# A change to a kernel

A Trainium2 kernel in raw Bass. Each change is traced through the code before it is run; then its result is given, and at the end why.

## The inputs

From the reference program:

~~~python
D_MODEL = 1024
BATCH = 1
SEQ = 1024
DEPTH = 1
DEC_BATCH = 8
DEC_SEQ = 1
PAST_LEN = 4096
PAGE_SIZE = 128
N_GROUPS = 4
W_GRP = D_MODEL // N_GROUPS
HEAD_DIM = 64
H_A = W_GRP // HEAD_DIM
H_C = W_GRP // HEAD_DIM
H_M = 4
HEAD_DIM_M = W_GRP // H_M
G_B = 4
GB_DIM = W_GRP // G_B
CHUNK = 128
QBLK = 128
C_PAIRS = ((128, 1), (512, 4), (2048, 16))
C_WIN = 2048
N_MEM = 256
N_BUCKETS = 32
MAX_DIST = 2048
CONV_W = 3
D_FF = ((8 * D_MODEL // 3 + 127) // 128) * 128
FORGET_BIAS_MEAN = 2.0
EPS = 1e-6
NEG = -1e30
PROJ_WIDTHS = (W_GRP, W_GRP, W_GRP, H_A, W_GRP, W_GRP, W_GRP, W_GRP, W_GRP, W_GRP)
D_IN = sum(PROJ_WIDTHS)
kernel_name = 'hybrid_fox_sgu_dilated_mem_decoder_step'
_drawn_inputs = setup_inputs
def setup_inputs(seed: int = 0) -> dict:
    key = jax.random.key(seed)
    ks = iter(jax.random.split(key, 40))
    def nrm(shape, scale=1.0):
        return scale * jax.random.normal(next(ks), shape, jnp.float32)
    n_pages = PAST_LEN // PAGE_SIZE
    n_used = DEC_BATCH * n_pages
    n_pool = n_used + (n_used + 3) // 4
    cw = min(C_WIN, PAST_LEN)
    page_table = jax.random.permutation(next(ks), n_pool)[:n_used].reshape(DEC_BATCH, n_pages).astype(jnp.int32)
    return {
        'x_prompt': nrm((BATCH, SEQ, D_MODEL)),
        'x_sample': nrm((DEC_BATCH, DEC_SEQ, D_MODEL)),
        'mem_prompt': nrm((BATCH, N_MEM, D_MODEL)),
        'cache_a_k': nrm((DEPTH, n_pool, PAGE_SIZE, H_A, HEAD_DIM)),
        'cache_a_v': nrm((DEPTH, n_pool, PAGE_SIZE, H_A, HEAD_DIM)),
        'cache_a_logf': jax.nn.log_sigmoid(FORGET_BIAS_MEAN + nrm((DEPTH, n_pool, PAGE_SIZE, H_A))),
        'cache_c_k': nrm((DEPTH, DEC_BATCH, cw, H_C, HEAD_DIM)),
        'cache_c_v': nrm((DEPTH, DEC_BATCH, cw, H_C, HEAD_DIM)),
        'cache_mem_k': nrm((DEPTH, DEC_BATCH, N_MEM, H_M, HEAD_DIM_M)),
        'cache_mem_v': nrm((DEPTH, DEC_BATCH, N_MEM, H_M, HEAD_DIM_M)),
        'state_ffn_conv': nrm((DEPTH, DEC_BATCH, CONV_W - 1, 2 * D_FF)),
        'page_table': page_table,
        'norm_mix': 1.0 + nrm((DEPTH, D_MODEL), 0.02),
        'w_in': nrm((DEPTH, D_MODEL, D_IN), D_MODEL ** -0.5),
        'b_forget': FORGET_BIAS_MEAN + nrm((DEPTH, H_A), 0.5),
        'qk_gain': 1.0 + nrm((DEPTH, 6, HEAD_DIM), 0.02),
        'w_spatial': nrm((DEPTH, G_B, CHUNK, CHUNK), CHUNK ** -0.5),
        'b_spatial': 1.0 + nrm((DEPTH, G_B, CHUNK), 0.1),
        'rel_bias': nrm((N_BUCKETS, H_C), 0.1),
        'norm_mem': 1.0 + nrm((DEPTH, D_MODEL), 0.02),
        'w_mem_kv': nrm((DEPTH, D_MODEL, 2 * W_GRP), D_MODEL ** -0.5),
        'norm_out': 1.0 + nrm((DEPTH, D_MODEL), 0.02),
        'w_out': nrm((DEPTH, D_MODEL, D_MODEL), D_MODEL ** -0.5),
        'norm_ffn': 1.0 + nrm((DEPTH, D_MODEL), 0.02),
        'w_up': nrm((DEPTH, D_MODEL, 2 * D_FF), D_MODEL ** -0.5),
        'conv_w': nrm((DEPTH, CONV_W, 2 * D_FF), CONV_W ** -0.5),
        'conv_b': nrm((DEPTH, 2 * D_FF), 0.02),
        'w_down': nrm((DEPTH, D_FF, D_MODEL), D_FF ** -0.5),
    }
def setup_inputs(seed=0):
    import zlib
    import numpy as np
    out = dict(_drawn_inputs(seed))
    spreads = {}
    factors = {'norm_mix': 2.825,
     'norm_mem': 2.837,
     'norm_out': 3.573,
     'norm_ffn': 2.936,
     'conv_b': 5.106}
    for name, (base, spread) in spreads.items():
        noise = np.random.default_rng([zlib.crc32(name.encode()), seed]).standard_normal(out[name].shape)
        drawn = base * np.exp(spread * noise) if base else spread * noise
        out[name] = jnp.asarray(drawn.astype(out[name].dtype))
    for name, factor in factors.items():
        out[name] = (out[name] * factor).astype(out[name].dtype)
    return out
~~~

## The kernel

This version passes the check below. Parts that the changes do not touch are left out, as marked.

~~~python
import math
import numpy as np
import concourse.bass as bass
from concourse import mybir
from concourse.alu_op_type import AluOpType as ALU
from contextlib import ExitStack
P = 128
DM, SEQ, NSAMP, NMEM = 1024, 1024, 8, 256
COLS = NSAMP + SEQ
KC = DM // P
NT = SEQ // P
WG, HD, NH = 256, 64, 4
DFF = 2816
FT = DFF // P
NGRP = FT // 2
# ... lines 16 to 71 left out
def build(nc, t):
# ... lines 73 to 77 left out
    with ctx:
# ... lines 79 to 144 left out
        rc, o2 = at("rc", [P, 2, 2], f32, o2)
# ... lines 146 to 168 left out
        qb, o = at("qb", [P, 8, WG], f32, o)
# ... lines 170 to 190 left out
        uhi, o6 = at("uhi", [P, 2, KC, 256], f32r, o6); ulo, o6 = at("ulo", [P, 2, KC, 256], f32r, o6)
# ... lines 192 to 194 left out
        fst, o6 = at("fst", [P, 2, DM], f32, o6)
        ahi, o6 = at("ahi", [P, 2, 2, COLS], f32r, o6); alo, o6 = at("alo", [P, 2, 2, COLS], f32r, o6)
        assert o6 <= x2off, (o6, x2off)
        ps = ctx.enter_context(nc.psum_tensor("ps", [P, 8, 512], f32))
# ... lines 199 to 219 left out
        def S(name):
            if name not in sems:
                sems[name] = ctx.enter_context(nc.semaphore(name))
            return sems[name]
# ... lines 224 to 243 left out
        def xwhere(i):
            c0, w = ((516, NMEM), (0, 516), (516, 516))[i // 8]
            return slice(c0, c0 + w), w, i % 8, 1 if i < 8 else 0
# ... lines 247 to 293 left out
        def load_pages(sp, pool, seq, group, slot, pages=range(4), dst=ring, sem="ring_ld"):
# ... lines 295 to 298 left out
        def ck_rows(cache, c, b0):
            if c == 0:
                v = cache[0, b0:b0 + 4, 1920:2048]
            elif c == 1:
# ... lines 303 to 390 left out
        def _(sp):
# ... lines 392 to 417 left out
            def outputs(k):
# ... lines 419 to 421 left out
                r = slice(tt * P, (tt + 1) * P)
# ... lines 423 to 452 left out
            for u, k in enumerate(units):
# ... lines 454 to 475 left out
                if k == (0, 4):
# ... lines 477 to 479 left out
                    sp.dma_start(qb[:, :, :], bass.AP(scr_qs.tensor, scr_qs[0].offset, [[0, P], [1, 8 * WG]]))\
# ... lines 481 to 515 left out
            for g in range(STEPS):
# ... lines 517 to 540 left out
                if g == 33:
                    sp.wait_ge(S("k_used"), NKA)
                    sp.wait_ge(S("qs_dram"), 48)
                    sp.dma_start(qb[:, :, :], bass.AP(scr_qs.tensor, scr_qs[1].offset, [[0, P], [1, 8 * WG]])).then_inc(S("qb_ld"), 16)
                if g - 1 in CMK_AT and CMK_AT[g - 1] + 4 < NCM:
                    k_load(NKA + 4 + CMK_AT[g - 1])
                if g == 46:
                    sp.wait_ge(S("k_used"), NKA + 6)
                    sp.dma_start(qb[:, :, :], bass.AP(scr_qs.tensor, scr_qs[2].offset, [[0, P], [1, 8 * WG]])).then_inc(S("qb_ld"), 16)
# ... lines 550 to 567 left out
            for h in range(NH):
                c = slice(h * HD, (h + 1) * HD)
# ... lines 570 to 585 left out
            for d in range(2, KC):
                if d >= 4:
                    sp.wait_ge(S("wo_split"), d - 1)
                    sp.dma_start(wost[d % 2][:, :, :], t["w_outL"][DORD[d]]).then_inc(S(f"wo_ld{d % 2}"), 16)
                if d < 6:
                    sp.dma_start(fst0[:, d - 2], upL[0, (d - 2) // 2, d % 2]).then_inc(S("f0_ld"), 16)
            sp.wait_ge(S("wo_split"), KC)
            def f_piece(i, src):
                sp.dma_start(fst[:, i % 2], src).then_inc(S(f"f_ld{i % 2}"), 16)
            for p in range(4, 8):
                if p >= 6:
                    sp.wait_ge(S("f_split"), p - 1)
# ... lines 598 to 611 stand in the diff
            for d in range(KC - 1):
                sp.wait_ge(S("f_free"), 4 + 12 * (NGRP - 1) + d + 1)
                sp.dma_start(t["o_yT"][:, d, :], x2[:, d, :]).then_inc(S("out"), 16)
            for ch in range(3):
                sp.wait_ge(S("last_add"), ch + 1)
                cs = slice(ch * CH, (ch + 1) * CH)
                sp.dma_start(t["o_yT"][:, KC - 1, cs], x2[:, KC - 1, cs]).then_inc(S("out"), 16)
            sp.wait_ge(S("out"), 16 * (1 + 1 + 1 + KC - 1 + 3))
        class PassTargets:
            def __init__(self, eng):
                self.eng, self.cur = eng, {}
            def wait(self, name, c):
                if c > self.cur.get(name, 0):
                    self.cur[name] = c
                    self.eng.wait_ge(S(name), c)
# ... lines 627 to 646 left out
        OPART = (slice(0, NSAMP + 3 * P), slice(NSAMP + 3 * P, NSAMP + 6 * P), slice(NSAMP + 6 * P, COLS))
# ... lines 648 to 652 left out
        def _(pe):
# ... lines 654 to 685 left out
            def page_sums():
                pe.wait_ge(S("lsuf"), 1)
                pe.wait_ge(S("lft_cp"), 2)
                for i in range(2):
                    v = slice(i * 512, (i + 1) * 512)
# ... lines 691 to 721 left out
            for u, k in enumerate(units):
# ... lines 723 to 735 left out
                elif bank[k] in (2, 3):
                    pe.wait_ge(S("rtab"), 4)
                c0 = 0 if tt == "S" else (516 + tt * P if b == 5 else NSAMP + tt * P)
                for kc in range(KC):
# ... lines 740 to 754 left out
                    elif kc == KC - 1:
# ... lines 756 to 927 left out
            def product(par, lhs_hi, lhs_lo, rhs_hi, rhs_lo, nk, before=None):
                for n in range(nk):
# ... lines 930 to 933 left out
                    for ch in range(3):
                        out = ps[:, 3 * par + ch, 0:CH]
                        cs = slice(ch * CH, (ch + 1) * CH)
# ... lines 937 to 971 left out
            for n, kc in enumerate(DORD):
                for ch in range(3):
                    out = ps[:, 3 + ch, 0:CH]
                    cs = slice(ch * CH, (ch + 1) * CH)
# ... lines 976 to 988 left out
            def up(k, before=None):
                half, j = k % 2, k // 2
                return product(k % 2, lambda kc: uhi[:, half, kc, j * P:(j + 1) * P],
                               lambda kc: ulo[:, half, kc, j * P:(j + 1) * P],
                               lambda kc: hhi[:, kc, :], lambda kc: hlo[:, kc, :], KC, before)
            def down(d, gp):
                return product(d % 2, lambda f: dhi[:, f, d * P:(d + 1) * P], lambda f: dlo[:, f, d * P:(d + 1) * P],
                               lambda f: ahi[:, gp, f, :], lambda f: alo[:, gp, f, :], 2)
            for k in range(4):
                pe.wait_ge(S("f_split"), 4)
                if k == 0:
                    pe.wait_ge(S("x2_add"), 7)
                elif k == 1:
                    pe.wait_ge(S("x2_add"), 8)
                else:
                    pe.wait_ge(S("f_free"), k - 1)
# ... lines 1005 to 1020 stand in the diff
                product(d % 2, lambda f: dlast_hi[:, f, d * P:(d + 1) * P], lambda f: dlast_lo[:, f, d * P:(d + 1) * P],
                        lambda f: ahi[:, 0, f, :], lambda f: alo[:, 0, f, :], 2).then_inc(S("f_pe"), 1)
            d = slice((KC - 1) * P, KC * P)
            pe.wait_ge(S("f_free"), 4 + 12 * (NGRP - 1) + KC - 2)
            for ch in range(3):
                out, cs = ps[:, 3 + ch, 0:CH], slice(ch * CH, (ch + 1) * CH)
                for f in range(2):
                    pe.matmul(out, dlast_hi[:, f, d], ahi[:, 0, f, cs], start=(f == 0), stop=False)
                    pe.matmul(out, dlast_hi[:, f, d], alo[:, 0, f, cs], start=False, stop=False)
                    m = pe.matmul(out, dlast_lo[:, f, d], ahi[:, 0, f, cs], start=False, stop=(f == 1))
                m.then_inc(S("last_pe"), 1)
        def ffn_waits(e, G):
            def w(name, base, per):
                e.wait_ge(S(name), base + per * (G - 1) if G else base - min(per, 4))
            return w
        @block.scalar
        def _(act):
            def split_hi(q):
# ... lines 1039 to 1042 left out
                act.activation(whi[:, q % NW, 0:w], wst[:, q % 4, 0:w], ACT.Copy).then_inc(S("w_hi"), 1)
            def x_hi(i):
# ... lines 1045 to 1048 left out
                act.activation(hhi[:, kc, c], xslot(i), ACT.Copy, scale=gain[:, g, kc:kc + 1]).then_inc(S("x_hi"), 1)
# ... lines 1050 to 1074 left out
            def second_half():
                for i in range(2 * KC, 3 * KC):
                    x_hi(i)
                    x_square(i)
                    if i in (19, 20):
                        act.wait_ge(S("lft_pe"), 4 * (i - 18))
                        act.activation(lft[:, i - 19].rearrange("p h c -> p (h c)"), ps[:, 4 + i - 19, :], ACT.Copy)\
                            .then_inc(S("lft_cp"), 1)
                act.wait_ge(S("lsuf"), 1)
            def bias_copies():
                act.wait_ge(S("rdram"), 32)
                for i in range(2):
                    act.wait_ge(S("lft_pe"), 8 + i + 1)
                    for b4 in range(4):
                        v = ps[:, 4 + i, :].rearrange("p (h b g) -> p b g h", h=NH, b=4)[:, b4]
                        m = act.activation(biasA[:, 4 * i + b4], v, ACT.Copy)
                    m.then_inc(S("lft_cp"), 1)
            for u, k in enumerate(units):
# ... lines 1093 to 1103 left out
                if b in COPY or b == 2:
                    if tt != "S":
                        wait_zo_free(act, k)
                    elif b == 1:
                        act.wait_ge(S("zs_norm"), 1)
                if b in COPY:
# ... lines 1110 to 1112 left out
                    m = act.activation(dst[:, c0:c0 + w], z[:, c0:c0 + w], ACT.Copy, scale=rx)
                if b == 2:
                    m = act.activation(dst[:, 0:512], z[:, :], ACT.Gelu_apprx_tanh, scale=rx)
                if b in NORM:
# ... lines 1117 to 1119 left out
                    m = act.activation(sq[0:r, NI[k] % 2, 0:nh * HD], z[:, c0:c0 + nh * HD], ACT.Square, scale=rx)
# ... lines 1121 to 1131 left out
                if k == (2, 4):
                    act.wait_ge(S("csum_pe"), 2)
                    act.activation(crow[:, 0, :], ps[0:32, 7, 64:64 + P], ACT.Copy).then_inc(S("crow"), 1)
                    act.activation(crow[:, 2, :], ones[0:32, :], ACT.Copy, scale=0.0).then_inc(S("crow"), 1)
# ... lines 1136 to 1139 left out
            def hi(H, piece):
                T_.wait("p_tp", PN[(H, piece)])
                i, p = int(piece[1]), H % 2
                if not two(H):
                    for a in range(2):
                        r0 = a * HD
                        if piece[0] == "q":
                            m = act.activation((q1c if i else qhl)[0:HD, p, a * 512:(a + 1) * 512], ps[r0:r0 + HD, 3, 0:512], ACT.Copy,
                                               scale=gcol(H, r0))
                        else:
                            c, z = slice(a * NMEM, (a + 1) * NMEM), ps[r0:r0 + HD, 3, 0:NMEM]
                            act.activation(khh[HD:P, p, c], z, ACT.Copy)
                            m = act.activation(khh[0:HD, p, c], z, ACT.Copy)
                    m.then_inc(S("p_hi"), 1)
                    return
                c, r0 = slice(i * 512, i * 512 + 512), p * HD
                if piece[0] == "q":
                    z = ps[r0:r0 + HD, 3 if H else FIRST[piece], 0:512]
                    act.activation(qhl[0:HD, p, c], z, ACT.Copy, scale=gcol(H, r0))
                    m = act.activation(q1c[0:HD, p, c], z, ACT.Copy, scale=gcol(H, r0))
                else:
                    z = ps[r0:r0 + HD, 3 if H else FIRST[piece], 0:512]
                    act.activation(khh[HD:P, p, c], z, ACT.Copy)
                    m = act.activation(khh[0:HD, p, c], z, ACT.Copy)
                m.then_inc(S("p_hi"), 1)
            def ex(g):
# ... lines 1166 to 1169 left out
                if two(g // NT):
                    m = act.activation(lg[:, g % 2, 0:W], lg[:, g % 2, 0:W], ACT.Exp, scale=-1.0, bias=nm[:, g % 2, 0:1])
                else:
                    for a in range(2):
                        c = slice(a * NMEM, (a + 1) * NMEM)
                        m = act.activation(lg[:, g % 2, c], SBANK(g % 2)[:, c], ACT.Exp, bias=nm[:, g % 2, 1 + a:2 + a])
                m.then_inc(S("s_exp"), 1)
            def eva(g):
# ... lines 1178 to 1180 left out
                act.activation(pts[:, g % 2, 0:nb, :].rearrange("p b c -> p (b c)"), ps[:, 4, 0:nb * P],
                               ACT.Copy).then_inc(S("s_eva"), 1)
            def set_copy(n, k):
# ... lines 1184 to 1186 left out
                act.activation(mkd[:, n, :], ps[:, 7, 0:WG], ACT.Copy).then_inc(S("acc_cp"), 1)
# ... lines 1188 to 1205 left out
            def w_out_hi(d):
# ... lines 1207 to 1209 left out
                act.activation(wohi[:, d % 2], wost[d % 2][:, :, :], ACT.Copy).then_inc(S("wo_hi"), 1)
            def turn_hi(x):
                r = NSAMP if XT[x] == "S" else P
                act.wait_ge(S("ot_pe"), x + 1)
                act.activation(ocols(hhi, x), OBANK(x, r), ACT.Copy).then_inc(S("o_hi"), 1)
# ... lines 1215 to 1274 left out
            def up_hi(i, src):
                half, q4 = i // 2, i % 2
                act.activation(uhi[:, half, 4 * q4:4 * q4 + 4, :].rearrange("p k c -> p (k c)"), src, ACT.Copy)\
                    .then_inc(S("f_hi"), 1)
# ... lines 1279 to 1290 left out
            for n, kc in enumerate(DORD):
# ... lines 1292 to 1294 left out
                act.activation(hhi[:, kc, :], x2[:, kc, :], ACT.Copy, scale=gain[:, 3, kc:kc + 1]).then_inc(S("h2_hi"), 1)
# ... lines 1296 to 1299 left out
            act.activation(rstd_bc[:, 0:NSAMP], ps[:, 6, 0:NSAMP], ACT.Sqrt, scale=1.0 / DM, bias=epsc[:, 0:1])                .then_inc(S("ms_cp"), 1)
            act.activation(rstd_bc[:, 520:COLS], ps[:, 7, :], ACT.Sqrt, scale=1.0 / DM, bias=epsc[:, 0:1]).then_inc(S("ms_cp"), 1)
            act.wait_ge(S("ms_pe"), 2)
            act.activation(rstd_bc[:, NSAMP:520], ps[:, 6, :], ACT.Sqrt, scale=1.0 / DM, bias=epsc[:, 0:1]).then_inc(S("ms_cp"), 1)
            def chain_affine(w, k, ft):
                cb = convA if k % 2 == 0 else convG
                w("f_free", 4 + k + 1, 12)
                act.activation(cb[:, NSAMP:COLS], uu[:, NSAMP:COLS], ACT.Identity, scale=conv[:, 2, ft],
# ... lines 1308 to 1311 left out
            def chain_hi(w, j, gp, first=False):
# ... lines 1313 to 1315 left out
                act.activation(ahi[:, gp, j, :], convA[:, :], ACT.Copy).then_inc(S("a_hi"), 1)
            def fts(G, half, j):
                return slice(half * FT + 2 * G + j, half * FT + 2 * G + j + 1)
            def group(w, G, gp, downs, ups):
                first = G == 0
                for k in range(4):
                    if downs and k < 2:
                        w(f"f_ld{k}", 16 * 3, 48)
                        w("f_pe", 4, 12)
                        act.activation(dhi[:, k, :], fst[:, k], ACT.Copy).then_inc(S("f_hi"), 1)
                    if k == 2:
                        chain_silu(w, 0)
                        chain_hi(w, 0, gp, first)
                    chain_affine(w, k, fts(G, k % 2, k // 2))
                    if first and k >= 2:
                        for i in (2 * k - 4, 2 * k - 3):
                            act.wait_ge(S(f"f_ld{i % 2}"), 16 * (1 + i // 2))
                            act.wait_ge(S("f_pe"), k + 1)
                            up_hi(i, fst[:, i % 2])
                chain_silu(w, 1)
                chain_hi(w, 1, gp, first)
                if ups:
                    for i in range(4):
# ... lines 1339 to 1344 stand in the diff
                group(ffn_waits(act, G), G, G % 2, True, True)
            wl = ffn_waits(act, NGRP - 1)
            group(wl, NGRP - 1, 0, True, False)
            for k in range(2):
                act.wait_ge(S(f"f_ld{k}"), 16 * (3 + 3 * (NGRP - 2) + 1))
                act.wait_ge(S("f_pe"), 4 + 12 * (NGRP - 2) + 4)
                act.activation(dlast_hi[:, k, :], fst[:, k], ACT.Copy).then_inc(S("f_hi"), 1)
        @block.vector
        def _(dve):
            chain = [0]
            def link(ins):
                chain[0] += 1
                ins.then_inc(S("dve_chain"), 1)
                dve.wait_ge(S("dve_chain"), chain[0])
# ... lines 1359 to 1364 left out
            def tables():
                for s in (0, 2, 4):
                    link(dve.tensor_scalar(gq[:, s, :], gq[:, s, :], QSCALE, None, ALU.mult))
                dve.wait_ge(S("tab_ld"), 48)
                for j in range(3):
                    w = min(512, NR - 512 * j)
                    dve.wait_ge(S("rt_pe"), (1, 2, 6)[j])
                    dve.tensor_tensor(rtab[:, 512 * j:512 * j + w], ps[0:NH, (2, 3, 5)[j], 0:w], rtab[:, 512 * j:512 * j + w],
                                      ALU.add).then_inc(S("rtab"), 1)
                for c in range(3):
                    n = CROWS[c]
                    m = dve.tensor_scalar(bsamp[0:n, c, :], ps[0:n, 5, 256 + NH * c:256 + NH * c + NH],
                                          cv("lm")[0:n, c:c + 1], None, ALU.add)
# ... lines 1378 to 1390 left out
            def x_lo(i):
                dve.wait_ge(S("x_hi"), i + 1)
                c, w, kc, g = xwhere(i)
                dve.scalar_tensor_tensor(out=hlo[:, kc, c], in0=xslot(i), scalar=gain[:, g, kc:kc + 1],
                                         in1=hhi[:, kc, c].bitcast(f32), op0=ALU.mult, op1=ALU.subtract)\
# ... lines 1396 to 1404 left out
            tables()
            def second_half():
                stat_copy(1)
                for i in range(2 * KC, 3 * KC):
                    x_lo(i)
                dve.wait_ge(S("lft_cp"), 2)
                dve.wait_ge(S("dve_set"), 5)
                dve.wait_ge(S("rdram"), 32)
                flat = lft[:, :, :, :].rearrange("p i h c -> p (i h c)")
                link(dve.tensor_tensor_scan(lscan[:, :], lmask[:, :], flat, 0.0, ALU.mult, ALU.add))
                sc = lscan[:, :].rearrange("p (s g) -> p s g", g=PAGES)
                dve.tensor_tensor(lmask[:, :].rearrange("p (s g) -> p s g", g=PAGES),
# ... lines 1417 to 1425 stand in the diff
                dve.tensor_reduce(out=out, in_=kv.rearrange("p g (h e) -> p (g h) e", e=HD), axis=AX.X, op=ALU.add)\
                    .then_inc(S("k_used"), 1)
            def reduce_sq(k):
                c0, nh, g0 = NORM[k[0]]
                r, i = rows(k), NI[k]
                dve.wait_ge(S("act_z"), UI[k] + 1)
                if i >= 2:
                    dve.wait_ge(S("rs_norm"), i - 1)
                dve.tensor_reduce(out=ssn[0:r, i % 2, 0:nh], in_=sq[0:r, i % 2, 0:nh * HD].rearrange("p (h e) -> p h e", e=HD),
                                  axis=AX.X, op=ALU.add).then_inc(S("ss_dve"), 1)
            def finish_norm(k):
                c0, nh, g0 = NORM[k[0]]
# ... lines 1438 to 1445 left out
                dve.scalar_tensor_tensor(out=dst.rearrange("p (h e) -> p h e", e=HD), in0=z, scalar=rsx[0:r, xi(k):xi(k) + 1],
                                         in1=rsn[0:r, i % 2, 0:nh].unsqueeze(2).broadcast_to([r, nh, HD]),
                                         op0=ALU.mult, op1=ALU.mult).then_inc(S("dve_z"), 1)
                dve.wait_ge(S("dve_z"), DI[k] + 1)
                gained = [a for a in range(nh // NH) if k[1] == "S" or g0 + a in (1, 3, 5)]
                for a in gained:
                    w = dst[:, a * WG:(a + 1) * WG].rearrange("p (h e) -> p h e", e=HD)
                    m = dve.tensor_tensor(w, w, gq[0:r, g0 + a:g0 + a + 1, :].broadcast_to([r, NH, HD]), ALU.mult)
# ... lines 1454 to 1460 left out
            def forget(k):
# ... lines 1462 to 1468 left out
                dve.scalar_tensor_tensor(out=out, in0=zview(k)[:, WG:WG + NH], scalar=rsx[0:r, xi(k):xi(k) + 1],
                                         in1=pv("bf", r), op0=ALU.mult, op1=ALU.add).then_inc(S("dve_z"), 1)
            def gate(tt):
# ... lines 1472 to 1475 left out
                for g in range(NH):
                    c = slice(g * HD, (g + 1) * HD)
                    m = dve.scalar_tensor_tensor(out=ob[:, tt % 2, c], in0=ps[:, 4 + tt % 2, c],
                                                 scalar=pv("bs")[:, g:g + 1], in1=zo[:, prompt_no[k] % 4, c],
                                                 op0=ALU.add, op1=ALU.mult)
# ... lines 1481 to 1485 left out
            def new_key(g):
# ... lines 1487 to 1489 left out
                link(dve.tensor_tensor(prod8[:, 0, :], zs[:, qo:qo + WG], zs[:, ko:ko + WG], ALU.mult))
                link(dve.tensor_reduce(out=sn, in_=prod8[:, 0, :].rearrange("p (h e) -> p h e", e=HD), axis=AX.X,
                                       op=ALU.add))
                if g == 0:
                    link(dve.tensor_tensor(sn, sn, lf[0:8, 32:36], ALU.subtract))
                else:
                    link(dve.scalar_tensor_tensor(out=sn, in0=pv("rb0", 8), scalar=float(np.float32(math.log(3.0))),
                                                  in1=sn, op0=ALU.add, op1=ALU.add))
                d = small[0:8, g, 96:128].rearrange("p (b h) -> p b h", b=8)
                link(dve.tensor_tensor(d, sn.unsqueeze(1).broadcast_to([8, 8, NH]),
                                       cv("dm", 8).rearrange("p (b h) -> p b h", b=8), ALU.add))
            def maxima(g, lo_, hi_):
                c = slice(NH * lo_, NH * hi_)
# ... lines 1503 to 1508 left out
            def column_max(i):
# ... lines 1510 to 1512 left out
                dve.tensor_scalar(mxb[0:b - a, :], ones[0:b - a, :], mx[0:b - a], None, ALU.mult).then_inc(S("mx"), 1)
# ... lines 1514 to 1517 left out
            def subtract_a(half):
                T_.wait("gmax", half + 1)
                mb = small[:, 0, 64:96].rearrange("p (b h) -> p b h", b=8)
                for b in range(4 * half, 4 * half + 4):
                    i = dve.tensor_tensor(sA[:, b], sA[:, b], mb[:, b:b + 1, :].broadcast_to([P, PAGES, NH]), ALU.subtract)
                i.then_inc(S("sub"), 1)
            def subtract_cm(g):
# ... lines 1525 to 1529 left out
                dve.tensor_tensor(v, v, m.unsqueeze(1).broadcast_to([P, nc_, 32]), ALU.subtract).then_inc(S("sub"), 1)
            def new_weight(g):
                t3 = small[0:8, g, 96:128]
                link(dve.tensor_tensor(t3, small[0:8, g, 64:96], cv("e8", 8), ALU.mult))
                link(dve.tensor_reduce(out=small[0:8, g, 132:136], in_=t3.rearrange("p (b h) -> p h b", b=8), axis=AX.X,
                                       op=ALU.add))
                dve.tensor_tensor(small[0:8, g, 136:140], small[0:8, g, 128:132], small[0:8, g, 132:136], ALU.subtract)\
                    .then_inc(S("en_sub"), 1)
            def key_sums(g):
                T_.wait("e_act", 2 if g == 0 else g + 2)
                dve.tensor_reduce(out=small[:, g, 32:64].rearrange("p (b h) -> p b h", b=8), in_=gview(g), axis=AX.X,
                                  op=ALU.add).then_inc(S("esum"), 1)
            def forget_bias(half):
# ... lines 1543 to 1545 left out
                link(dve.tensor_tensor(v, v, biasA[:, 4 * half:4 * half + 4].rearrange("p b g h -> p (b g h)"), ALU.add))
            def early_softmax():
                forget_bias(0)
                new_key(0)
                maxima(0, 0, 4)
            T_ = PassTargets(dve)
            pending = None
            for u, k in enumerate(units):
                b, tt = k
                for q in CT[u]:
                    split_lo(q)
                grans = list(K_AT[u])
                def granule(n):
# ... lines 1559 to 1565 stand in the diff
                if u == 0:
                    dve.wait_ge(S("rs_row"), 1)
                if pending:
                    finish_norm(pending)
                    pending = None
                for n in grans:
                    granule(n)
                if k == (0, "S"):
                    second_half()
                if k == (0, 3):
                    stat_copy(2)
                    dve.wait_ge(S("rs_row"), 3)
# ... lines 1578 to 1583 left out
                if k == (1, NT - 1):
                    dve.wait_ge(S("dve_z"), DI[k] + 1)
                    dve.scalar_tensor_tensor(out=fb[:, :], in0=fa[:, :], scalar=-1.0, in1=fa[:, :], op0=ALU.mult,
                                             op1=ALU.min).then_inc(S("forget"), 1)
                if k == (2, "S"):
# ... lines 1589 to 1592 left out
                    dve.tensor_tensor_scan(npre[:, :], cv("rs"), lf[:, 0:32], 0.0, ALU.mult, ALU.subtract)\
# ... lines 1594 to 1612 left out
            def lo(H, piece):
                T_.wait("p_hi", PN[(H, piece)])
                i, p = int(piece[1]), H % 2
                if not two(H):
                    for a in range(2):
                        r0 = a * HD
                        if piece[0] == "q":
                            q_, c = q1c if i else qhl, slice(a * 512, (a + 1) * 512)
                            m = dve.scalar_tensor_tensor(out=q_[HD:P, p, c], in0=ps[r0:r0 + HD, 3, 0:512], scalar=gcol(H, r0),
                                                         in1=q_[0:HD, p, c].bitcast(f32), op0=ALU.mult, op1=ALU.subtract)
                        else:
                            c = slice(a * NMEM, (a + 1) * NMEM)
# ... lines 1625 to 1628 left out
                c, r0 = slice(i * 512, i * 512 + 512), p * HD
                if piece[0] == "q":
                    m = dve.scalar_tensor_tensor(out=qhl[HD:P, p, c], in0=ps[r0:r0 + HD, 3 if H else FIRST[piece], 0:512],
                                                 scalar=gcol(H, r0), in1=qhl[0:HD, p, c].bitcast(f32),
                                                 op0=ALU.mult, op1=ALU.subtract)
# ... lines 1634 to 1651 left out
            def score(g):
# ... lines 1653 to 1656 left out
                if two(H):
# ... lines 1658 to 1666 left out
                    dve.tensor_tensor_reduce(out=lg[:, g % 2, 0:W], in0=SBANK(g % 2)[:, 0:W], in1=bias_, scale=-1.0,
                                             scalar=3.0e38, op0=ALU.add, op1=ALU.min, accum_out=nm[:, g % 2, 0:1])\
                        .then_inc(S("s_nm"), 1)
                else:
                    T_.wait("s_exp", g - 1)
                    dve.tensor_reduce(out=nm[:, g % 2, 1:3], in_=SBANK(g % 2)[:, 0:W].rearrange("p (a c) -> p a c", a=2), axis=AX.X,
                                      op=ALU.max, negate=True).then_inc(S("s_nm"), 1)
            def evb(g):
                nb = nblk(g)
                if nb > 4:
                    T_.wait("s_tpb", big_to[g + 1])
                    T_.wait("s_pv", g - 1)
                    dve.tensor_copy(pts[:, g % 2, 4:nb, :].rearrange("p b c -> p (b c)"),
                                    ps[:, 5, 0:(nb - 4) * P]).then_inc(S("s_evb"), 1)
            def out(g):
                grp, hh = HEADS[g // NT]
# ... lines 1683 to 1696 stand in the diff
                grp, c, b0 = cm[i]
                nk = CROWS[c] if grp == DIL else P
                kv = ring[0:nk, i % 4]
                T_.wait("qb_ld", 32 if grp == DIL else 48)
                T_.wait(f"ring_ld{i % 4}", k_total(NKA + i))
                link(dve.tensor_tensor(kv, kv, qb[0:nk, b0:b0 + 4, :], ALU.mult))
                dst = (sC if grp == DIL else sM)[0:nk, c, b0:b0 + 4, :]
                dve.tensor_reduce(out=dst, in_=kv.rearrange("p b (h e) -> p (b h) e", e=HD), axis=AX.X, op=ALU.add)\
                    .then_inc(S("k_used"), 1)
            def dil_bias():
                T_.wait("k_used", NKA + 6)
                for c in range(3):
                    nk = CROWS[c]
                    m = dve.tensor_tensor(sC[0:nk, c], sC[0:nk, c], bsamp[0:nk, c:c + 1, :].broadcast_to([nk, 8, NH]),
                                          ALU.add)
                link(m)
            def w_out(d):
                dve.wait_ge(S(f"wo_ld{d % 2}"), 16 * (d // 2 + 1))
                g = gain[:, 2, :].unsqueeze(2).broadcast_to([P, KC, P])
                dve.tensor_tensor(wost[d % 2][:, :, :], wost[d % 2][:, :, :], g, ALU.mult).then_inc(S("wo_gain"), 1)
# ... lines 1717 to 1720 left out
            def scale_early(tt):
                T_.wait("rs_o", 2)
                dve.tensor_scalar(oN[:, tt, 0:WG], oN[:, tt, 0:WG], rso[:, tt:tt + 1], None, ALU.mult)
                v = oN[:, tt, 2 * WG:4 * WG].rearrange("p (g c) -> p g c", g=2)
                dve.tensor_tensor(v, v, rso[:, 8 + tt:24 + tt:8].unsqueeze(2).broadcast_to([P, 2, WG]), ALU.mult)
            def scale_last(x):
                tt = XT[x]
                T_.wait("rs_o", 3 if x < 2 else 4 if x < 5 else 5)
                dve.tensor_scalar(oN[:, tt, WG:2 * WG], oN[:, tt, WG:2 * WG], rso[:, 24 + tt:25 + tt], None, ALU.mult)\
# ... lines 1730 to 1733 left out
            def bc(ap):
                return ap.unsqueeze(2).broadcast_to([8, NH, HD])
            def sample_gate():
                link(dve.tensor_tensor(by_head(prod8[:, 1, :]), by_head(v_), bc(pv("w00", 8)), ALU.mult))
                link(dve.tensor_tensor(by_head(prod8[:, 1, :]), by_head(prod8[:, 1, :]), bc(pv("b0", 8)), ALU.add))
                dve.tensor_tensor(oS[:, 2, :], prod8[:, 1, :], u_, ALU.mult).then_inc(S("oS"), 1)
                dve.wait_ge(S("oS"), 1)
            def sample_out(g):
                dve.wait_ge(S("acc_ld"), 16 * 12)
                if g == 0:
                    link(dve.tensor_tensor(acc8[:, 0:2], acc8[:, 0:2], acc8[:, 2:4], ALU.add))
                    link(dve.tensor_tensor(acc8[:, 0], acc8[:, 0], acc8[:, 1], ALU.add))
# ... lines 1746 to 1751 left out
                if g < 2:
                    link(dve.tensor_tensor(dd, den, en, ALU.add))
                    link(dve.reciprocal(rd, dd))
                    link(dve.tensor_tensor(by_head(prod8[:, 0, :]), by_head(vv), bc(en), ALU.mult))
                    link(dve.tensor_tensor(prod8[:, 0, :], prod8[:, 0, :], acc, ALU.add))
                    dve.tensor_tensor(by_head(oS[:, pos, :]), by_head(prod8[:, 0, :]), bc(rd), ALU.mult)\
                        .then_inc(S("oS"), 1)
                    dve.wait_ge(S("oS"), g + 2)
                else:
                    link(dve.reciprocal(rd, den))
                    dve.tensor_tensor(by_head(oS[:, pos, :]), by_head(acc), bc(rd), ALU.mult).then_inc(S("oS"), 1)
# ... lines 1763 to 1766 left out
            for g in range(STEPS + 3):
                H, s = divmod(g, NT)
                if 0 <= g - 2 < STEPS:
                    evb(g - 2)
                if g < STEPS:
                    score(g)
                piece = prep_piece(*divmod(g - 1, NT)) if g else None
                if piece:
                    lo((g - 1) // NT + 1, piece)
                if g in K_STEP:
                    n = K_STEP[g]
                    T_.wait(f"ring_ld{n % 4}", k_total(n))
# ... lines 1779 to 1785 stand in the diff
                if g in TURN_MAX:
                    column_max(TURN_MAX[g])
                if g in SEND_MAX:
                    max_copy(SEND_MAX[g])
                if g == 2:
                    subtract_a(0)
                if g == 32:
                    forget_bias(1)
                    maxima(0, 4, 8)
                if g == 35:
                    subtract_a(1)
                    new_weight(0)
# ... lines 1798 to 1851 left out
            dve.tensor_tensor(oS[:, :, :], oS[:, :, :], rso[0:8, 32:36].unsqueeze(2).broadcast_to([8, 4, WG]), ALU.mult)\
                .then_inc(S("o_scaled"), 1)
            turn_lo(8)
            def add_x(d):
# ... lines 1856 to 1861 left out
                if d < 2:
                    for ch, cs in enumerate(OPART):
                        m = dve.tensor_tensor(x2[:, e, cs], ps[:, 3 * d + ch, 0:cs.stop - cs.start], x2[:, e, cs], ALU.add)
                else:
                    m = dve.tensor_tensor(c3(x2[:, e, :]), U3(d % 2), c3(x2[:, e, :]), ALU.add)
                m.then_inc(S("x2_add"), 1)
            def up_lo(i, src):
                half, q4 = i // 2, i % 2
                v = (slice(None), half, slice(4 * q4, 4 * q4 + 4))
                dve.tensor_tensor(ulo[v].rearrange("p k c -> p (k c)"), src,
                                  uhi[v].rearrange("p k c -> p (k c)").bitcast(f32), ALU.subtract).then_inc(S("f_split"), 1)
            def add_sq(d):
# ... lines 1874 to 1876 left out
                else:
                    dve.wait_ge(S("sacc"), d)
                    dve.tensor_tensor(sacc[:, :], sacc[:, :], sqx[:, :], ALU.add).then_inc(S("sacc"), 1)
            for d in range(KC):
# ... lines 1881 to 1888 left out
                if d >= 4:
                    dve.wait_ge(S("f_hi"), d - 3)
                    up_lo(d - 4, fst0[:, d - 4])
            for n, kc in enumerate(DORD):
# ... lines 1893 to 1895 left out
                dve.scalar_tensor_tensor(out=hlo[:, kc, :], in0=x2[:, kc, :], scalar=gain[:, 3, kc:kc + 1],
                                         in1=hhi[:, kc, :].bitcast(f32), op0=ALU.mult, op1=ALU.subtract)\
                    .then_inc(S("h2_split"), 1)
            add_sq(KC - 1)
            def bt(a):
                return a.unsqueeze(2).broadcast_to([P, 2 * FT, NSAMP])
            tmp = u10[:, :, 10:18]
            dve.wait_ge(S("x2_ldb"), 80)
            link(dve.tensor_tensor(sbase[:, :, :], stT[:, :, 0, :], bt(conv[:, 0, :]), ALU.mult))
            link(dve.tensor_tensor(tmp, stT[:, :, 1, :], bt(conv[:, 1, :]), ALU.mult))
            link(dve.tensor_tensor(sbase[:, :, :], sbase[:, :, :], tmp, ALU.add))
            link(dve.tensor_tensor(sbase[:, :, :], sbase[:, :, :], bt(conv[:, 3, :]), ALU.add))
            link(dve.tensor_copy(u10[:, :, 10:18], stT[:, :, 1, :]))
            dve.wait_ge(S("ms_cp"), 3)
            link(dve.reciprocal(rstd_bc[:, :], rstd_bc[:, :]))
            def fts(G, half, j):
                return slice(half * FT + 2 * G + j, half * FT + 2 * G + j + 1)
            def unit(w, G, k, ft, between=None):
                cb = convA if k % 2 == 0 else convG
                if k > 0 or G > 0:
                    w("tap2", 4 + k, 4)
                w("f_pe", 4 + k + 1, 12)
                dve.tensor_tensor(c3(uu[:, :]), U3(k % 2), c3(rstd_bc[:, :]), ALU.mult).then_inc(S("f_free"), 1)
                w("f_free", 4 + k + 1, 12)
                dve.tensor_copy(u10[:, ft, 0:2], uu[:, COLS - 2:COLS].unsqueeze(1))
                dve.tensor_copy(u10[:, ft, 2:10], uu[:, 0:NSAMP].unsqueeze(1))
                dve.scalar_tensor_tensor(out=cb[:, 0:NSAMP], in0=uu[:, 0:NSAMP], scalar=conv[:, 2, ft],
                                         in1=sbase[:, ft, :].rearrange("p o b -> p (o b)"), op0=ALU.mult, op1=ALU.add)\
# ... lines 1924 to 1929 left out
                dve.scalar_tensor_tensor(out=pc, in0=uu[:, NSAMP - 1:COLS - 1], scalar=conv[:, 1, ft], in1=pc,
                                         op0=ALU.mult, op1=ALU.add).then_inc(S("tap1"), 1)
# ... lines 1932 to 1934 left out
                dve.scalar_tensor_tensor(out=pc, in0=uu[:, NSAMP - 2:COLS - 2], scalar=conv[:, 0, ft], in1=pc,
                                         op0=ALU.mult, op1=ALU.add).then_inc(S("tap2"), 1)
            def gated(w, j, gp, between=None):
                w("silu", 2 + j + 1, 2)
                w("tap2", 4 + 2 * j + 2, 4)
                dve.tensor_tensor(convA[:, :], convA[:, :], convG[:, :], ALU.mult).then_inc(S("cmul"), 1)
# ... lines 1941 to 1946 left out
            def add_down(w, d, G=None):
                w("f_pe", 8 + d + 1, 12)
                dve.tensor_tensor(c3(x2[:, d, :]), U3(d % 2), c3(x2[:, d, :]), ALU.add).then_inc(S("f_free"), 1)
            def last_down_lo(k):
                dve.wait_ge(S("f_hi"), 8 + 6 * (NGRP - 2) + 2 + k + 1)
                dve.tensor_tensor(dlast_lo[:, k, :], fst[:, k], dlast_hi[:, k, :].bitcast(f32), ALU.subtract)\
                    .then_inc(S("f_split"), 1)
            def group(w, G, gp, downs, ups):
                G0 = G == 0
                for k in range(4):
                    if downs and k < 2:
                        w("f_hi", 8 + k + 1, 6)
                        dve.tensor_tensor(dlo[:, k, :], fst[:, k], dhi[:, k, :].bitcast(f32), ALU.subtract)\
                            .then_inc(S("f_split"), 1)
                    if k == 2:
                        gated(w, 0, gp)
                    unit(w, G, k, fts(G, k % 2, k // 2), (lambda: add_down(w, 0)) if downs and k == 3 else None)
                    if G0 and k >= 2:
                        for i in (2 * k - 4, 2 * k - 3):
                            dve.wait_ge(S("f_hi"), 4 + i + 1)
                            up_lo(i, fst[:, i % 2])
                if downs:
                    add_down(w, 1)
                gated(w, 1, gp, (lambda: add_down(w, 2)) if downs else None)
                if downs:
# ... lines 1972 to 1979 stand in the diff
            group(w0, 0, 0, False, False)
            for G in range(1, NGRP - 1):
                group(ffn_waits(dve, G), G, G % 2, True, True)
            group(ffn_waits(dve, NGRP - 1), NGRP - 1, 0, True, False)
            for d in range(KC - 1):
                dve.wait_ge(S("f_pe"), 4 + 12 * (NGRP - 1) + d + 1)
                dve.tensor_tensor(c3(x2[:, d, :]), U3(d % 2), c3(x2[:, d, :]), ALU.add).then_inc(S("f_free"), 1)
            for ch in range(3):
                dve.wait_ge(S("last_pe"), ch + 1)
                cs = slice(ch * CH, (ch + 1) * CH)
                dve.tensor_tensor(x2[:, KC - 1, cs], ps[:, 3 + ch, 0:CH], x2[:, KC - 1, cs], ALU.add).then_inc(S("last_add"), 1)
        @block.gpsimd
        def _(pool):
            pool.memset(nhalf[:, :], -0.5).then_inc(S("pool_chain"), 1)
            chain = [1]
            def inverse_rms(out, src, width, done, value):
                r = src.shape[0]
                n = src.shape[1]
                pool.tensor_scalar(out, src, 1.0 / width, EPS, ALU.mult, ALU.add).then_inc(S("pool_chain"), 1)
                chain[0] += 1
                pool.wait_ge(S("pool_chain"), chain[0])
                pool.tensor_tensor(out, out, nhalf[0:r, 0:n], ALU.pow).then_inc(S(done), 1)
            def x_add(i):
# ... lines 2003 to 2009 left out
                pool.tensor_tensor(sacx[:, c], sacx[:, c], (sqt0 if i % 2 else sqt1)[:, 0:w], ALU.add).then_inc(S("x_acc"), 1)
# ... lines 2011 to 2051 left out
            pool.wait_ge(S("q_ones"), 1)
            pool.memset(q1c[HD:HD + 2, 1, :].bitcast(f32), 1.0).then_inc(S("q_ones"), 1)
            pool.wait_ge(S("q_ones"), 2)
            for k in range(NV):
                if k == 54:
                    pool.wait_ge(S("o_sq"), 16)
                    inverse_rms(rso[:, 0:16], sso[:, 0:16], WG, "rs_o", 1)
                if k == 62:
                    pool.wait_ge(S("o_sq"), 24)
                    inverse_rms(rso[:, 16:24], sso[:, 16:24], WG, "rs_o", 2)
                v_load(k)
            for n, a, b in ((26, 6, 8), (29, 3, 6), (32, 0, 3)):
                pool.wait_ge(S("o_sq"), n)
# ... lines 2065 to 2070 stand in the diff
           conv_w, conv_b, w_down):
    import concourse.bacc as bacc
    from concourse.bass_utils import run_bass_kernel_spmd as run
    a = lambda x: np.asarray(x)
    xp, xs, mem = a(x_prompt)[0], a(x_sample)[:, 0], a(mem_prompt)[0]
    fmaj = lambda x: x.T.reshape(KC, P, -1).transpose(1, 0, 2)
    vec = lambda v: a(v).reshape(-1, P).T
    order = [0, 1, 4, 5, 2, 3, 6, 7]
    state = a(state_ffn_conv)[0].reshape(NSAMP, 2, 2 * FT, P).transpose(3, 2, 1, 0)
    wide = lambda v: np.broadcast_to(a(v).reshape(1, -1), (P, a(v).size))
    cw, cb = a(conv_w)[0], a(conv_b)[0]
    prm = np.concatenate([
        vec(cw[0]), vec(cw[1]), vec(cw[2]), vec(cb),
# ... lines 2084 to 2086 left out
    wu = a(w_up)[0].reshape(2, 4, P, 2, NGRP, 256)
    arrays = {
# ... lines 2089 to 2095 left out
        "w_upL": wu.transpose(4, 3, 0, 2, 1, 5).reshape(NGRP, 2, 2, P, 4 * 256),
# ... lines 2097 to 2123 left out
~~~

## The check

Each version is built for the chip and then run in the instruction-level simulator with its race detector on. The run must end, and the outputs must be finite and agree with the reference within bounds. A version can fail by a data race, a semaphore race, a deadlock, NaN or inf, wrong values, a read of memory that it has not written, or a refusal by the build. The simulator fills memory that was never written with NaN and refuses most reads of bytes that still belong to an earlier tile.

## Change 1, to the kernel above

~~~diff
--- before.py
+++ after.py
@@ -598,14 +598,25 @@
                 f_piece(p, upL[p // 4, (p % 4) // 2, p % 2])
             for G in range(1, NGRP - 1):
                 for i in range(6):
-                    sp.wait_ge(S("f_split"), G * 6 + (i + 1))
+                    if i < 2:
+                        if G > 1:
+                            sp.wait_ge(S("u_lo"), 16 * (4 * (G - 2) + 3 + i))
+                        else:
+                            sp.wait_ge(S("f_split"), 7 + i)
+                    elif i < 4:
+                        sp.wait_ge(S("f_split"), 8 + 2 * (G - 1) + i - 1)
+                    else:
+                        sp.wait_ge(S("u_lo"), 16 * (4 * (G - 1) + i - 3))
                     if i < 2:
                         f_piece(i, dnL[G * 2 + (i - 2)])
                     else:
                         f_piece(i, upL[G + 1, (i - 2) // 2, i % 2])
             for i in range(4):
+                if i < 2:
+                    sp.wait_ge(S("u_lo"), 16 * (4 * (NGRP - 3) + 3 + i))
+                else:
+                    sp.wait_ge(S("f_split"), 8 + 2 * (NGRP - 2) + i - 1)
                 p = 8 + 6 * (NGRP - 2) + i
-                sp.wait_ge(S("f_split"), p - 1)
                 f_piece(p, dnL[2 * (NGRP - 2) + i])
             sp.wait_ge(S("a_split"), 2 * NGRP)
             sp.dma_start(t["o_u10"], u10[:, :, :]).then_inc(S("out"), 16)
@@ -1005,16 +1016,18 @@
                 up(k, h2_ready if k == 0 else None).then_inc(S("f_pe"), 1)
             for G in range(1, NGRP):
                 for k in range(4):
-                    if k < 2:
-                        pe.wait_ge(S("f_split"), 6 * G + 2 * k)
+                    if k < 2 and G == 1:
+                        pe.wait_ge(S("f_split"), 6 + 2 * k)
+                    elif k < 2:
+                        pe.wait_ge(S("u_lo"), 16 * (4 * (G - 2) + 2 * (k + 1)))
                     pe.wait_ge(S("f_free"), 12 * (G - 1) + 3 + k)
                     up(k).then_inc(S("f_pe"), 1)
-                pe.wait_ge(S("f_split"), 6 * G + 4)
+                pe.wait_ge(S("f_split"), 8 + 2 * G)
                 pe.wait_ge(S("a_split"), 2 * G)
                 for d in range(KC):
                     pe.wait_ge(S("f_free"), 12 * (G - 1) + 7 + d)
                     down(d, 1 - G % 2).then_inc(S("f_pe"), 1)
-            pe.wait_ge(S("f_split"), 6 * NGRP)
+            pe.wait_ge(S("f_split"), 8 + 2 * (NGRP - 2) + 4)
             pe.wait_ge(S("a_split"), 2 * NGRP)
             for d in range(KC - 1):
                 pe.wait_ge(S("f_free"), 4 + 12 * (NGRP - 1) + d - 1)
@@ -1339,6 +1352,8 @@
                         w(f"f_ld{i % 2}", 16 * (4 + i // 2), 48)
                         w("f_pe", 7 + i // 2, 12)
                         up_hi(i, fst[:, i % 2])
+                        v = (slice(None), i // 2, slice(4 * (i % 2), 4 * (i % 2) + 4))
+                        act.activation(ulo[v].rearrange("p k c -> p (k c)"), fst[:, i % 2], ACT.Copy, scale=-1.0).then_inc(S("u_neg"), 1)
             w0 = ffn_waits(act, 0)
             group(w0, 0, 0, False, False)
             for G in range(1, NGRP - 1):
@@ -1417,9 +1432,12 @@
                                   sc[:, :, PAGES - 1:PAGES].broadcast_to([P, 2 * NH * P // PAGES, PAGES]), sc, ALU.subtract)\
                     .then_inc(S("lsuf"), 1)
                 dve.wait_ge(S("rs_row"), 2)
+            multiplied = {}
             def k_mul(n):
                 kv = ring[:, n % 4]
-                dve.tensor_tensor(kv, kv, qb[:, n // 8:n // 8 + 1, :].broadcast_to([P, 4, WG]), ALU.mult).then_inc(S("k_mul"), 1)
+                dve.tensor_tensor(kv, kv, qb[:, n // 8:n // 8 + 1, :].broadcast_to([P, 4, WG]), ALU.mult).then_inc(S("dve_chain"), 1)
+                chain[0] += 1
+                multiplied[n] = chain[0]
             def k_sum(n):
                 kv = ring[:, n % 4]
                 out = sA[:, n // 8, 4 * (n % 8):4 * (n % 8) + 4, :]
@@ -1559,7 +1577,7 @@
                     dve.wait_ge(S("qb_ld"), 16)
                     dve.wait_ge(S(f"ring_ld{n % 4}"), k_total(n))
                     k_mul(n)
-                    dve.wait_ge(S("k_mul"), n + 1)
+                    dve.wait_ge(S("dve_chain"), multiplied[n])
                     k_sum(n)
                 if grans:
                     granule(grans.pop(0))
@@ -1683,14 +1701,16 @@
                 T_.wait("s_pv", g + 1)
                 col = OCOL[grp] + hh * HD
                 if two(g // NT):
-                    dve.reciprocal(rc[:, g % 2, 0:1], ps[:, 6, HD:HD + 1]).then_inc(S("s_rc"), 1)
-                    T_.wait("s_rc", g + 1)
+                    dve.reciprocal(rc[:, g % 2, 0:1], ps[:, 6, HD:HD + 1]).then_inc(S("dve_chain"), 1)
+                    chain[0] += 1
+                    T_.wait("dve_chain", chain[0])
                     dve.tensor_scalar(oN[:, qtile(g), col:col + HD], ps[:, 6, 0:HD], rc[:, g % 2, 0:1],
                                       None, ALU.mult).then_inc(S("s_o"), 1)
                 else:
                     z = ps[:, 6, 0:2 * (HD + 1)].rearrange("p (a e) -> p a e", a=2)
-                    dve.reciprocal(rc[:, g % 2, :].unsqueeze(2), z[:, :, HD:HD + 1]).then_inc(S("s_rc"), 1)
-                    T_.wait("s_rc", g + 1)
+                    dve.reciprocal(rc[:, g % 2, :].unsqueeze(2), z[:, :, HD:HD + 1]).then_inc(S("dve_chain"), 1)
+                    chain[0] += 1
+                    T_.wait("dve_chain", chain[0])
                     dve.tensor_tensor(oN[:, qtile(g), col:col + 2 * HD].rearrange("p (a e) -> p a e", a=2), z[:, :, 0:HD],
                                       rc[:, g % 2, :].unsqueeze(2).broadcast_to([P, 2, HD]), ALU.mult).then_inc(S("s_o"), 1)
             def cm_dot(i):
@@ -1779,7 +1799,7 @@
                     k_mul(n)
                 if g - 1 in K_STEP:
                     n = K_STEP[g - 1]
-                    T_.wait("k_mul", n + 1)
+                    T_.wait("dve_chain", multiplied[n])
                     k_sum(n)
                 if g >= 3:
                     out(g - 3)
@@ -1972,8 +1992,7 @@
                     for d in range(3, KC):
                         add_down(w, d)
                         if ups and d < KC - 1:
-                            w("f_hi", 10 + d - 2, 6)
-                            up_lo(d - 3, fst[:, (d - 3) % 2])
+                            pass
                         elif not ups and d in (3, 4):
                             last_down_lo(d - 3)
             w0 = ffn_waits(dve, 0)
@@ -2065,6 +2084,11 @@
                 inverse_rms(rso[:, 24 + a:24 + b], sso[:, 24 + a:24 + b], WG, "rs_o", n)
             pool.wait_ge(S("o_sq"), 36)
             inverse_rms(rso[0:8, 32:36], sso[0:8, 32:36], WG, "rs_o", 4)
+            for n in range(4 * (NGRP - 2)):
+                v = (slice(None), n % 4 // 2, slice(4 * (n % 2), 4 * (n % 2) + 4))
+                pool.wait_ge(S("u_neg"), n + 1)
+                pool.dma_start(ulo[v].rearrange("p k c -> p (k c)"), fst[:, n % 2], accum_op=ALU.add).then_inc(S("u_lo"), 16)
+                pool.wait_ge(S("u_lo"), 16 * (n + 1))
 def kernel(x_prompt, x_sample, mem_prompt, cache_a_k, cache_a_v, cache_a_logf, cache_c_k, cache_c_v,
            cache_mem_k, cache_mem_v, state_ffn_conv, page_table, norm_mix, w_in, b_forget, qk_gain,
            w_spatial, b_spatial, rel_bias, norm_mem, w_mem_kv, norm_out, w_out, norm_ffn, w_up,
~~~

### Trace

1. The hunks in order.
 - SP feed loop and its tail: the waits before `f_piece` into `fst[:, 0/1]` move from `f_split` to a mix of `f_split` and the new `u_lo`.
 - PE: waits before `up`, `down` and the last product are recounted.
 - ACT: after each `up_hi` of a middle group, a new `ACT.Copy` with `scale=-1.0` writes `ulo` from `fst` and increments `u_neg`.
 - DVE `k_mul`, the granule and the step loop: `k_mul` becomes `dve_chain` plus the dict `multiplied`.
 - DVE `out`: `s_rc` becomes `dve_chain`.
 - DVE `group`: `up_lo` for G >= 1 is removed, with its `f_hi` wait.
 - Pool: 36 accumulating DMAs `fst` -> `ulo`, with semaphore `u_lo`.

2. Trip counts. `DFF = 2816`, so FT = 22 and NGRP = 11. Groups G = 1..9 have `ups`, four pieces each, so 36 `u_neg` increments. Pool runs `range(4 * (NGRP - 2))` = 36 trips. Group 0 has `ups` False; its four pieces come through `first and k >= 2` and still use DVE `up_lo`, four `f_split` increments. The counts match.

3. `f_split` totals. Before group 0 there are 4 (d = 4..7), and group 0 brings the total to 8. Each G >= 1 adds only the two `dlo` increments, so 8 + 2G after G. G = 10 adds two more from `last_down_lo`, giving 30. PE's `8 + 2 * G` is 10 at G = 1, 18 at G = 5 and 28 at G = 10. The final wait is 8 + 18 + 4 = 30. None exceeds what is produced.

4. PE's `up` operands. At G = 1 the waits are 6 and 8, meaning group 0 pieces 0,1 (half 0) and 2,3 (half 1). At G = 2 they are `u_lo` 32 and 64: DMAs n = 0,1 and n = 2,3, whose `n % 4 // 2` is half 0 then half 1. At G = 10 they are 544 and 576, and 576 = 16 * 36 is the last DMA. Does this also cover `uhi`? The chain is `up_hi`, then the negation on the same ACT queue, then `u_neg`, then the DMA, then `u_lo`. ACT is strict FIFO, and `u_neg` belongs to the later instruction; the kernel already signals two ACT writes with the last one's increment in `hi`. Covered.

5. SP reuse of `fst`.
 - G = 1, i = 0,1: `f_split` 7, 8 are group 0 pieces 2, 3, the last users of slots 0, 1.
 - G = 1, i = 2,3: waits 9, 10 are the two `dlo` reads. i = 4,5: `u_lo` 16 and 32 are n = 0, 1, the readers of the pieces in slots 0, 1.
 - G = 2, i = 0,1: `u_lo` 48 and 64 are n = 2, 3, slots 0, 1.
 - G = 9: i = 0,1 wait for 16 * 31 and 16 * 32, the last two DMAs of G = 8; i = 4,5 wait for 16 * 33 and 16 * 34.
 - Tail: i = 0,1 wait for 16 * 35 and 16 * 36; i = 2,3 wait for `f_split` 27 and 28, the `dlo` of G = 10.

 Each wait covers the ACT and DMA reads of a slot, or its DVE read. No overwrite is left open.

6. Can the negation overwrite `ulo` while PE reads it? ACT waits `w("f_pe", 7 + i // 2, 12)` before both writes. At G = 1 that is 7 for half 0 and 8 for half 1. `f_pe` is 4 after group 0, and the ups k = 0..3 use halves 0, 1, 0, 1, so 7 ends half 0 and 8 ends half 1. The negation follows on the same queue, so it is closed by that wait. The DMA follows `u_neg`, so it starts after the base value is written.

7. Is `u_lo` a safe DMA count? The Trainium skill's DMA page says partial sums of two in-flight DMAs sharing a semaphore can meet a wait early. Pool ends each trip with `pool.wait_ge(S("u_lo"), 16 * (n + 1))`, so only one is in flight, and every waiter asks a multiple of 16. The same page warns about accumulates beside other accesses of the same bytes; steps 4 to 6 order them all.

8. Deadlock? Trace G = 1. SP's i = 4 waits for DMA 0, which needs ACT piece 0. That needs the load i = 2 (behind `f_split` 9) and `f_pe` 7. `f_pe` 7 depends on group 0 pieces and DVE's `f_free`, none of which needs DMA 0. At G = 2 PE waits for DMAs of G = 1, and ACT issues their negations at the end of its G = 1 group, before anything of G = 2. Pool reaches the loop after `o_sq` 36, a phase that ends before the FFN. DVE no longer takes part in these splits, and its `f_hi` waits for `dlo` keep the stride 6 that ACT still produces. No cycle is found.

9. Value and legality of the DMA.
 - ACT stores -fst rounded to f32r, which is minus `uhi` if rounding is symmetric in sign. Adding `fst` gives `fst - hi`, the removed subtraction.
 - Shapes: `fst[:, n % 2]` is [128, 1024]. The `ulo` slice of four 256-wide rows flattens to a contiguous 1024.
 - Source is f32 and destination f32r. The Trainium skill's DMA page says such a destination always casts, and that both cast and accumulate belong to GpSimd. The issuer is `pool`.
 - Does the cast come before or after the add? If the source were rounded first, `ulo` would be zero and the low product lost. The Trainium skill does not say, nor whether both features may be combined in one DMA. This stays an open risk with no printed line showing a fault.
 - `ACT.Copy` with an immediate scale already occurs in `crow`'s `scale=0.0`, and f32r output in `up_hi`.

10. `k_mul` through `dve_chain`. `multiplied[n] = chain[0]` is stored after the increment is counted. All printed increments are DVE's own, so a wait at that value needs k_mul(n) and everything counted before it. A granule waits directly; the step loop multiplies at g and sums at g + 1, and `multiplied[n]` exists by then. Does an intervening `link` break? It counts one more and waits for the larger total, which includes the multiplication. `PassTargets` skips only a value it has itself already exceeded, and the counter only grows. Closed.

11. `out` through `dve_chain`. Both branches increment once, count once and wait `chain[0]` before reading `rc`. `rc[:, g % 2]` keeps its read-after-write wait, which the Trainium skill's Vector page requires on the same engine. No printed line still waits on `s_rc` or `k_mul`; left-out lines cannot be checked.

12. Tail aliases. `dlast_hi` waits for `f_pe` 4 + 108 + 4 = 116, after the last up of G = 10, which itself waited for `u_lo` 576. So even if it shares storage with the up weights, every DMA has landed.

13. Weighing. All counts, slots and orders close. The riskiest new access is the accumulate into `ulo`, closed toward PE by `pe.wait_ge(S("u_lo"), 16 * (4 * (G - 2) + 2 * (k + 1)))` and toward `fst` reuse by SP's `u_lo` waits. What remains is the f32 to f32r accumulate: first a possible build refusal, next a possible loss of the low part. The forecast is a pass.

Verdict before the run: it passes the check (chance of passing: 70 in 100).

### Result

The version passed the check. It also gave the right result on a Trainium2 chip.

## Why change 1 passed

A near version failed with a data race:

~~~text
RaceCondition: Single-core race (core 0)
READ(uhi_136) without proper synchronization with prior op WRITE(uhi_136) which is Activation instruction #663, but this READ is only synchronized with Activation instructions through #661.
Prior Instruction I-16670 : ACT Activation wait:S[f_pe]>=7 out=[dt.float32r@uhi_136_set:[[4096, 128], [1, 1024]]] in=[dt.float32@fst_142_set:[[2048, 128], [1, 1024]], 0, 1, 0] func=ActivationFunctionType.Copy  update:S[f_hi]++1
Current Instruction I-16671 : ACT Activation out=[dt.float32r@ulo_137_set:[[4096, 128], [1, 1024]]] in=[dt.float32@uhi_136_set:[[4096, 128], [1, 1024]], 0, -1, 0] func=ActivationFunctionType.Copy  update:S[u_neg]++1
~~~

From that version to this one:

~~~diff
--- before.py
+++ after.py
@@ -1354,6 +1354,5 @@
                         up_hi(i, fst[:, i % 2])
                         v = (slice(None), i // 2, slice(4 * (i % 2), 4 * (i % 2) + 4))
-                        act.activation(ulo[v].rearrange("p k c -> p (k c)"), uhi[v].rearrange("p k c -> p (k c)").bitcast(f32),
-                                       ACT.Copy, scale=-1.0).then_inc(S("u_neg"), 1)
+                        act.activation(ulo[v].rearrange("p k c -> p (k c)"), fst[:, i % 2], ACT.Copy, scale=-1.0).then_inc(S("u_neg"), 1)
             w0 = ffn_waits(act, 0)
             group(w0, 0, 0, False, False)
~~~

The easiest place to break is the added negation. It must yield minus `uhi`, yet it sits directly behind the `up_hi` that writes `uhi` on the same engine. The printed line takes its input from `fst[:, i % 2]`, so its read depends only on the load that ACT already awaited through `w(f"f_ld{i % 2}", 16 * (4 + i // 2), 48)`. At G = 1 those waits are 64 and 80.

The near version read `uhi[v]` instead. Its message names the pair: I-16670 writes `uhi_136` after `S[f_pe]>=7`. I-16671 reads it with no wait, synchronized only through Activation #661, while the write is #663. The deciding rule comes from that message: queue order on ACT does not order a read after a write.

Reading `fst` stays safe because SP reuses a slot that a negation has read only after `u_lo`, and Pool starts each DMA only after `u_neg`. The last reuse of this kind waits for 16 * 35 and 16 * 36. Each accumulate ends at `pool.wait_ge(S("u_lo"), 16 * (n + 1))`, so one is in flight at a time. In the earlier passing kernel DVE read `uhi` in `up_lo` behind an `f_hi` wait.

The trace in hindsight. The forecast was right. One sentence of step 10 is inexact, since `if c > self.cur.get(name, 0)` also skips a value equal to the one last waited for, which does no harm. Steps 2 and 4 to 7 carried it: 36 accumulates, `u_lo` 544 and 576 for the last group, slot reuse at 16 * 35 and 16 * 36, and one DMA in flight.

Step 9 compared the negation's value with minus `uhi`, but the trace never asked whether the negation reads `uhi` behind `up_hi`, which is the point the near version failed on. Step 4 let ACT queue order make `u_neg` cover `up_hi`; that concerns completion toward PE, not a read of `uhi` by ACT itself, and the pass accepts it in the simulator.

Step 9 left cast with accumulate open. The build, the simulated values and the chip result settle that for this DMA. Steps 8 and 11 rested partly on left-out lines.

To carry over. When an instruction is added behind another on ScalarE, check whether it reads that one's output. If it does, it needs a wait; reading the original, already awaited source avoids the dependency.
